# A change to a kernel

A Trainium2 kernel in Tile for eight cores. Each change is traced through the code before it is run; then its result is given, and at the end why.

## The inputs

From the reference program:

~~~python
D_MODEL = 2048
BATCH = 1
SEQ = 256
DEPTH = 1
HEAD_DIM = 128
MIX_WIDTH = D_MODEL
NSA_HEADS = MIX_WIDTH // 2 // HEAD_DIM
NSA_KV_GROUPS = 2
NSA_HPG = NSA_HEADS // NSA_KV_GROUPS
MOBA_HEADS = MIX_WIDTH // 2 // HEAD_DIM
CMP_LEN = 32
CMP_STRIDE = 16
CMP_HIDDEN = HEAD_DIM
SEL_LEN = 64
SEL_TOPK = 16
WINDOW = 512
MOBA_BLOCK = 256
MOBA_TOPK = 3
D_FF = 4 * D_MODEL
ROPE_THETA = 10000.0
EPS = 1e-6
NSA_Q_CHUNK = 64
MOBA_Q_CHUNK = 16
NSA_Q_W = NSA_HEADS * HEAD_DIM
NSA_KV_W = NSA_KV_GROUPS * HEAD_DIM
NSA_GATE_W = 3 * NSA_HEADS
MOBA_W = MOBA_HEADS * HEAD_DIM
IN_WIDTHS = (NSA_Q_W,) + (NSA_KV_W,) * 6 + (NSA_GATE_W, MOBA_W, MOBA_W, MOBA_W)
IN_COLS = sum(IN_WIDTHS)
kernel_name = 'hymba_nsa_moba_sandwich_adaln_block'
_drawn_inputs = setup_float32
def setup_float32(seed: int = 0) -> dict:
    key = jax.random.key(0)
    ks = jax.random.split(key, 18)
    nrm = lambda k, shape, s: jax.random.normal(k, shape, jnp.float32) * s
    L = DEPTH
    return {
        'x': nrm(ks[0], (BATCH, SEQ, D_MODEL), 1.0),
        'c': nrm(ks[1], (BATCH, D_MODEL), 1.0),
        'w_ada': nrm(ks[2], (L, D_MODEL, 6 * D_MODEL), 0.5 * D_MODEL ** -0.5),
        'b_ada': nrm(ks[3], (L, 6 * D_MODEL), 0.01),
        'pre_norm_mix': 1.0 + nrm(ks[4], (L, D_MODEL), 0.05),
        'post_norm_mix': 1.0 + nrm(ks[5], (L, D_MODEL), 0.05),
        'w_in': nrm(ks[6], (L, D_MODEL, IN_COLS), D_MODEL ** -0.5),
        'cmp_k_pos': nrm(ks[7], (L, CMP_LEN, HEAD_DIM), 0.1),
        'cmp_k_w1': nrm(ks[8], (L, CMP_LEN * HEAD_DIM, CMP_HIDDEN), (CMP_LEN * HEAD_DIM) ** -0.5),
        'cmp_k_w2': nrm(ks[9], (L, CMP_HIDDEN, HEAD_DIM), CMP_HIDDEN ** -0.5),
        'cmp_v_pos': nrm(ks[10], (L, CMP_LEN, HEAD_DIM), 0.1),
        'cmp_v_w1': nrm(ks[11], (L, CMP_LEN * HEAD_DIM, CMP_HIDDEN), (CMP_LEN * HEAD_DIM) ** -0.5),
        'cmp_v_w2': nrm(ks[12], (L, CMP_HIDDEN, HEAD_DIM), CMP_HIDDEN ** -0.5),
        'w_o': nrm(ks[13], (L, MIX_WIDTH, D_MODEL), MIX_WIDTH ** -0.5),
        'pre_norm_ffn': 1.0 + nrm(ks[14], (L, D_MODEL), 0.05),
        'post_norm_ffn': 1.0 + nrm(ks[15], (L, D_MODEL), 0.05),
        'w_up': nrm(ks[16], (L, D_MODEL, D_FF), D_MODEL ** -0.5),
        'w_down': nrm(ks[17], (L, D_FF, D_MODEL), D_FF ** -0.5),
    }
def setup_float32(seed=0):
    import zlib
    import numpy as np
    out = dict(_drawn_inputs(seed))
    spreads = {}
    factors = {'b_ada': 3.394,
     'pre_norm_mix': 4.004,
     'post_norm_mix': 3.463,
     'cmp_k_pos': 8.0,
     'cmp_v_pos': 9.184,
     'pre_norm_ffn': 3.57,
     'post_norm_ffn': 3.918}
    for name, (base, spread) in spreads.items():
        noise = np.random.default_rng([zlib.crc32(name.encode()), seed]).standard_normal(out[name].shape)
        drawn = base * np.exp(spread * noise) if base else spread * noise
        out[name] = __import__('jax').numpy.asarray(drawn.astype(out[name].dtype))
    for name, factor in factors.items():
        out[name] = (out[name] * factor).astype(out[name].dtype)
    return out
def setup_inputs():
    return {k: jnp.asarray(v).astype(jnp.bfloat16) for k, v in setup_float32(0).items()}
~~~

## The kernel

This version passes the check below. Parts that the changes do not touch are left out, as marked.

~~~python
import math
import ml_dtypes
import numpy as np
import concourse.bass as bass
from concourse import mybir
from concourse.libnrt import (
    TRN2_NUM_CORES_PER_NODE as NODE,
    PhysicalAddress,
    get_dma_mask_from_physical,
    logical_to_physical_core_id,
)
from concourse.kernels.custom_comms.operand import DstId, remote_transfer
BF = mybir.dt.bfloat16
# ... lines 14 to 18 left out
D = 2048
T = 256
DH = 128
EPS = 1e-6
NEG = -1e30
INV_RT_D = 1.0 / math.sqrt(D)
# ... lines 25 to 28 left out
def _routes(logical, node4, dsts, per):
    src = logical_to_physical_core_id(logical, node4, trn_type="TRN2")
# ... lines 31 to 33 left out
    for d, dst in sorted(cand, key=lambda c: get_dma_mask_from_physical(src, c[1]).bit_count()):
        free = get_dma_mask_from_physical(src, dst) & ~taken
# ... lines 36 to 40 left out
        out.append((d, DstId(rid=pa.rid, pnc=pa.pnc), mask))
    return out
def _tables():
# ... lines 44 to 48 left out
    sc = DH ** -0.5
    rope = np.concatenate([cos, sin], 1).astype(np.float32)
    role = np.zeros((2, 128, 6), np.float32)
    role[0] = [1, 0, sc, 0, 0, 1]
    role[1] = [0, 1, 1, 0, sc, 0]
    p = np.arange(128)
    ident = np.eye(128)
# ... lines 56 to 61 left out
    cb = np.concatenate([ident, mask, cm.reshape(128, 32), tok], 1).astype(ml_dtypes.bfloat16)
    bones = (p[:, None] // 8 == p[None, :] // 8).astype(np.float32)
    return rope, role, cb, bones
def kernel(tc, ins, outs):
# ... lines 66 to 70 left out
    dep = mybir.DependencyInfo(mybir.DependencyClass.Sync, mybir.DependencyReason.DATA)
    chain = []
    window = [3]
    held = []
    def load(dst, src, small=False):
        h = nc.sync.dma_start(out=dst, in_=src)
        if small:
            return h
        if len(chain) >= window[0]:
            tc.add_manual_dep(h.ins, chain[-window[0]].ins.name, dep, reason="load window")
        while held:
            tc.add_manual_dep(h.ins, held.pop().ins.name, dep, reason="an exchange goes first")
        chain.append(h)
        return h
    with (
        tc.sbuf_pool(name="w", bufs=1) as wp,
        tc.sbuf_pool(name="a", bufs=1) as ap,
        tc.sbuf_pool(name="tmp", bufs=2) as tp,
        tc.sbuf_pool(name="w8", bufs=12) as w8,
        tc.psum_pool(name="pm", bufs=3) as pm,
        tc.psum_pool(name="pss", bufs=3) as ps_s,
        tc.psum_pool(name="pst", bufs=2) as ps_t,
    ):
# ... lines 94 to 97 left out
        kvr = ap.tile([128, 6, 272], BF, name="kvr")
        qkr = ap.tile([128, 4, 256], BF, name="qkr")
        call = ap.tile([128, 8, 32], F32, name="call")
        orx = [[ap.tile([128, 1024], BF, name=f"orx{h}{q}") for q in range(2)] for h in range(2)]
        hrx = [ap.tile([128, 8, 16, 16], BF, name=f"hrx{h}") for h in range(2)]
        drx = [[ap.tile([128, n], BF, name=f"drx{h}{q}") for q, n in enumerate(w_)]
               for h, w_ in enumerate([[1024, 1024], [1024, 512, 512]])]
        frx = [ap.tile([128, 8, 256], BF, name=f"frx{h}") for h in range(2)]
        shared = [modall, modall2, modall3, modall4, kvr, qkr, call, *orx[0], *orx[1], *hrx, *drx[0], *drx[1], *frx]
# ... lines 107 to 113 left out
        def vload(dst, n, key):
            nc.sync.dma_start(out=dst[16 * n:16 * n + 16, :], in_=ins[key][0].rearrange("(k f) -> k f", k=16))
        vec1 = wp.tile([32, 128], BF, name="vec1")
        vec2 = wp.tile([48, 128], BF, name="vec2")
        x = w8.tile([128, 2, D], BF, name="w8")
        load(x[:, 0], ins["x"][0, 0:128, :])
# ... lines 120 to 123 left out
        load(x[:, 1], ins["x"][0, 128:256, :])
        ident = cb[:, 0:128]
# ... lines 126 to 132 left out
        nc.sync.dma_start(out=brow[:], in_=ins["b_ada"][0:1, :].rearrange("o (j c) -> o j c", j=6)[:, :, bass.ds(pid * 256, 256)])
        wada = {}
        def load_ada(j):
            wada[j] = w8.tile([128, 16, 256], BF, name="w8")
            v = ins["w_ada"][0, :, bass.ds(pid * 256 + 2048 * j, 256)].rearrange("(k p) c -> p k c", p=128)
            for q in range(2):
# ... lines 139 to 149 stand in the diff
        hT = w8.tile([128, 16, T], BF, name="w8")
        load_in(0, 0)
        wu, wd = [], []
        wuv = ins["w_up"][0].rearrange("(k p) c -> p k c", p=128)
        wdv = ins["w_down"][0].rearrange("(k p) c -> p k c", p=128)
        def load_up(n):
            m, q = divmod(n, 2)
            if q == 0:
                wu.append(w8.tile([128, 16, 256], BF, name="w8"))
            load(wu[m][:, 8 * q:8 * q + 8], wuv[:, 8 * q:8 * q + 8, 256 * m:256 * m + 256])
        def load_down():
            n = len(wd)
            w = w8.tile([128, 8, 512], BF, name="w8")
            wd.append(w)
# ... lines 164 to 168 left out
        ):
# ... lines 170 to 182 left out
            def inv_sqrt(dst, src):
                lg = tp.tile([128, 1], F32, name="lg")
                nc.scalar.activation(lg[:], src, AF.Ln, bias=eps[:])
                nc.scalar.activation(dst, lg[:], AF.Exp, scale=-0.5)
            def gather(dst, src):
                sem = next(sems)
                inc = cc.remote_dma_broadcast_einops(dst, src, remote_sem=sem, repeat="R p f -> S p R f")
                cc.wait_inc(sem, inc, acquire=[dst])
            def alltoall(dst, src):
                sem = next(sems)
                inc = cc.remote_dma_broadcast_einops(dst, src, remote_sem=sem, rearrange="R (S t) f -> S (R t) f",
# ... lines 194 to 199 left out
            for q in range(2):
                sqx = tp.tile([128, D], BF, name="osrc")
                nc.scalar.activation(sqx[:], x[:, q], AF.Square, scale=INV_RT_D, accum_out=ss[:, q:q + 1])
                inv_sqrt(rstd[:, q:q + 1], ss[:, q:q + 1])
                nc.vector.tensor_scalar(diag[:, q], ident, rstd[:, q:q + 1], None, op0=ALU.mult)
            pv = ps_t.tile([128, 32], BF, name="pt")
            nc.tensor.transpose(pv[:], vec1[:], ident[0:32, 0:32])
            px = {}
            for q in range(2):
                for g in range(2):
                    px[q, g] = (ps_s.tile([128, 8, 128], BF, name="sc") if q and g else pm.tile([128, 8, 128], BF, name="mm"))
                    for k in range(8):
                        nc.tensor.transpose(px[q, g][:, k], x[:, q, 1024 * g + 128 * k:1024 * g + 128 * k + 128], ident)
# ... lines 213 to 216 left out
            nc.scalar.activation(ec[:], vt[:, 0:16], AF.Exp, scale=-1.0)
            nc.vector.tensor_scalar(ec[:], ec[:], 1.0, None, op0=ALU.add)
            nc.vector.reciprocal(ec[:], ec[:])
            sil = ap.tile([128, 16], BF, name="sil")
            nc.vector.tensor_mul(sil[:], ec[:], vt[:, 0:16])
            for q in range(2):
                pb_ = ps_t.tile([128, 128], F32, name="pt")
                nc.tensor.matmul(pb_[:], lhsT=ones[:], rhs=diag[:, q], start=True, stop=True)
                nc.scalar.copy(rstdB[:, q], pb_[:])
# ... lines 226 to 231 stand in the diff
                    for i in range(2):
                        c = 2 * n + i
                        nc.tensor.matmul(pa[:, c:c + 1], lhsT=brow[0:1, j, 128 * i:128 * i + 128],
                                         rhs=one[0:1, 0:1], start=True, stop=False)
                        for k in range(16):
                            nc.tensor.matmul(pa[:, c:c + 1], lhsT=wada[j][:, k, 128 * i:128 * i + 128],
                                             rhs=sil[:, k:k + 1], start=False, stop=(k == 15))
                return nc.scalar.copy(ms, pa[:, 0:2 * len(js)])
# ... lines 240 to 245 stand in the diff
            load(rope[:], rope_d[:, :])
            role = wp.tile([128, 6], F32, name="role")
            load(role[:], role_d[bass.ds(par, 1), :, :].rearrange("o p c -> p (o c)"), small=True)
# ... lines 249 to 258 stand in the diff
            for k in range(16):
                a_, b_ = am[:, k // 2, k % 2:k % 2 + 1], modall[:, k // 2, k % 2:k % 2 + 1]
                if k % 3 == 1:
                    nc.scalar.activation(hT[:, k], xsT[k // 8][:, k % 8], AF.Identity, scale=a_, bias=b_)
                else:
                    nc.vector.tensor_scalar(hT[:, k], xsT[k // 8][:, k % 8], a_, b_, op0=ALU.mult, op1=ALU.add)
            rtab = []
            for s in range(3):
                rt = wp.tile([128, 2, 256], F32, name=f"rtab{s}")
                nc.gpsimd.tensor_scalar(rt[:, 0], rope[:, 0:256], role[:, 2 * s:2 * s + 1], role[:, 2 * s + 1:2 * s + 2],
# ... lines 269 to 278 stand in the diff
                        nc.tensor.matmul(pc[:], lhsT=wc[s][:, k, 128 * i:128 * i + 128], rhs=hT[:, k],
                                         start=(k == 0), stop=(k == 15))
                    half = tp.tile([128, 256], F32, name="half")
                    nc.scalar.copy(half[0:64], pc[64:128])
                    nc.scalar.copy(half[64:128], pc[0:64])
                    t1 = tp.tile([128, 256], F32, name="t1")
# ... lines 285 to 290 stand in the diff
                if sent:
                    slot, counts, src = sent[0]
                    if counts[r]:
                        cc.wait_inc(slot, counts[r], acquire_for_writing=[src], block_collective=True)
            def arms():
                for arm in tc.SwitchCoreId([ENG.Pool], n=4 * NODE):
# ... lines 297 to 299 left out
            def send(s):
                y = ys[s]
                sem, mine = next(sems), next(sems)
                for arm, r in arms():
                    if s == 0:
                        if r < 6:
                            cc.remote_dma_fused([
                                remote_transfer(dst_ids=[did], dma_engine_mask=m, remote_sem=sem.sem,
                                                src=y[:, d // 4], dst=kvr[:, r, 0:256])
                                for d, did, m in _routes(arm.logical, arm.node_id_4 & 1, list(range(8)), 2)], local_sem=mine)
                    else:
                        slot = (r & 1) + 2 * (s - 1)
                        cc.remote_dma_fused([
                            remote_transfer(dst_ids=[did], dma_engine_mask=m, remote_sem=sem.sem,
                                            src=y[:, d & 1], dst=qkr[:, slot])
                            for d, did, m in _routes(arm.logical, arm.node_id_4 & 1, [r & 6, r | 1], 8)], local_sem=mine)
                sent[:] = [(mine, [16 if s or r < 6 else 0 for r in range(8)], y[:])]
                cc.wait_inc(sem, 12 if s == 0 else 16, acquire=[kvr[:] if s == 0 else qkr[:, 2 * s - 2:2 * s]],
                            expected_ns=2000)
            held.append(project(0))
            send(0)
            cw1 = wp.tile([128, 2, 8, 128], BF, name="cw1")
            cw2 = wp.tile([128, 2, 128], BF, name="cw2")
# ... lines 323 to 332 stand in the diff
                for q in range(2):
                    nc.tensor.transpose(pvt[:, q], srcv[:, 128 * q:128 * q + 128], ident)
                nc.scalar.copy(V[b][:], pvt[:])
            qn, qm = qkr[:, 3], qkr[:, 0]
            keys = [kvr[:, 2], kvr[:, 4], qkr[:, 1]]
            kc = ap.tile([128, 16], BF, name="kc")
            vc = ap.tile([16, 128], BF, name="vc")
            nm = [ap.tile([128, 4], F32, name=f"nm{h}") for h in range(2)]
            sm = [ap.tile([128, 4], F32, name=f"sm{h}") for h in range(2)]
            nm3 = ap.tile([128, 2], F32, name="nm3")
            sm3 = ap.tile([128, 2], F32, name="sm3")
            place, P, PT = {}, {}, {}
# ... lines 345 to 348 left out
            def score(h, b, where):
                w = 128 * (h + 1)
                qs = slice(128 * h, 128 * h + 128)
                place[h, b] = where
                if b < 3:
                    nc.tensor.matmul(where, lhsT=(qm if b == 2 else qn)[:, qs], rhs=keys[b][:, 0:w], start=True, stop=False)
                    nc.tensor.matmul(where[:, w - 128:w], lhsT=ident, rhs=cmask, start=False, stop=True)
                else:
                    nc.tensor.matmul(where, lhsT=qn[:, qs], rhs=kc[:], start=True, stop=False)
                    nc.tensor.matmul(where, lhsT=ident, rhs=kmask[:, h], start=False, stop=True)
            def lows(dst, src):
                nc.vector.tensor_reduce(dst, src, AX.X, ALU.max, negate=True)
            def power(h, b):
                if b < 3:
                    n_, s_ = nm[h][:, b:b + 1], sm[h][:, b:b + 1]
                else:
                    n_, s_ = nm3[:, h:h + 1], sm3[:, h:h + 1]
                nc.scalar.activation(P[h, b][:], place[h, b], AF.Exp, bias=n_, accum_out=s_)
            def weigh(h, b):
                p_ = P[h, b][:]
                if b == 2:
                    nc.vector.tensor_scalar(p_, p_, sm[h][:, 2:3], None, op0=ALU.mult)
                elif b == 3:
                    nc.vector.tensor_scalar(p_, p_, sm3[:, h:h + 1], gt[:, h, 0:1], op0=ALU.mult, op1=ALU.mult)
                else:
                    nc.vector.tensor_scalar(p_, p_, sm[h][:, b:b + 1], gt[:, h, b + 1:b + 2], op0=ALU.mult, op1=ALU.mult)
            def flip(h, b):
                pT = ps_t.tile([128, h + 1, 128], BF, name="pt")
                if b == 3:
                    nc.tensor.transpose(pT[0:16, 0], P[h, b][:], ident)
                    nc.vector.tensor_copy(PT[h, b][0:16, 0], pT[0:16, 0])
                    return
                for k in range(h + 1):
                    nc.tensor.transpose(pT[:, k], P[h, b][:, 128 * k:128 * k + 128], ident)
                if b == 0:
                    nc.scalar.copy(PT[h, b][:], pT[:])
                else:
                    nc.vector.tensor_copy(PT[h, b][:], pT[:])
            def mix(h):
                pn = ps_t.tile([128, 2, 128], F32, name="pt")
                for k in range(h + 1):
                    nc.tensor.matmul(pn[:, 1], lhsT=V[2][:, k], rhs=PT[h, 2][:, k], start=(k == 0), stop=(k == h))
                for b in range(2):
                    for k in range(h + 1):
                        nc.tensor.matmul(pn[:, 0], lhsT=V[b][:, k], rhs=PT[h, b][:, k], start=(b == 0 and k == 0), stop=False)
                nc.tensor.matmul(pn[:, 0], lhsT=vc[:], rhs=PT[h, 3][0:16, 0], start=False, stop=True)
                oT = ap.tile([128, 2, 128], BF, name=f"oT{h}")
                nc.vector.tensor_copy(oT[:], pn[:])
                return oT
            def out_proj(h, oT, osrc, n):
                pw = pm.tile([128, 512], F32, name="mm")
                for s in range(2):
                    nc.tensor.matmul(pw[:], lhsT=oT[:, s], rhs=wo[:, s, 512 * n:512 * n + 512],
                                     start=(s == 0), stop=(s == 1))
                if n % 2:
                    nc.scalar.copy(osrc[:, 512 * n:512 * n + 512], pw[:])
                    alltoall(orx[h][n // 2][:], osrc[:, 1024 * (n // 2):1024 * (n // 2) + 1024])
                else:
                    nc.vector.tensor_copy(osrc[:, 512 * n:512 * n + 512], pw[:])
            wo = w8.tile([128, 2, D], BF, name="w8")
            def load_wo(s):
                load(wo[:, s], ins["w_o"][0, bass.ds(pid * 128 + 1024 * s, 128), :])
# ... lines 411 to 415 left out
            def rows(vec, name):
                pr_ = ps_t.tile([128, 2, 128], BF, name="pt")
                vb = vec.rearrange("p (c i) -> p i c", i=2)
                wide = ap.tile([128, 2, 16, 8], BF, name=name + "w")
                for i in range(2):
                    nc.vector.tensor_copy(wide[:, i], vb[:, i].unsqueeze(1).broadcast_to([128, 16, 8]))
                    nc.tensor.transpose(pr_[:, i], wide[:, i].rearrange("p t c -> p (t c)"), ident)
# ... lines 423 to 432 stand in the diff
                jk = tp.tile([128, 256], F32, name="jk")
                sq = ap.tile([128, 1], F32, name=name)
                nc.scalar.activation(jk[:], src, AF.Square, scale=INV_RT_D, accum_out=sq[:])
                return sq
            def across(sq, name):
                pq = ps_t.tile([128, 1], F32, name="pt")
                nc.tensor.matmul(pq[:], lhsT=bones[:], rhs=sq[:], start=True, stop=True)
                rs = ap.tile([128, 1], F32, name=name)
                inv_sqrt(rs[:], pq[:])
# ... lines 442 to 466 stand in the diff
                                     af[:].unsqueeze(3).broadcast_to([128, 8, 2, 16]))
                done = nc.vector.tensor_add(hsrc[:], v1[:], modall4[:, :, 0:2].unsqueeze(3).broadcast_to([128, 8, 2, 16]))
# ... lines 469 to 477 stand in the diff
                nc.tensor.transpose(pp[:], cpos[:], ident[0:16, 0:16])
                posT = ap.tile([128, 2, 8], BF, name="posT")
                nc.vector.tensor_copy(posT[:], pp[:].rearrange("p (s l) -> p s l", s=2))
# ... lines 481 to 494 stand in the diff
                bones = wp.tile([128, 128], F32, name="bones")
                load(bones[:], bones_d[:, :], small=True)
                xown = wp.tile([128, 2, 256], BF, name="xown")
# ... lines 498 to 613 stand in the diff
            pus = {}
            def up(h, m):
                if m % 4 == 0:
                    pus[h] = pm.tile([128, 4, 128], F32, name="mm")
                pu = pus[h]
                for k in range(16):
                    nc.tensor.matmul(pu[:, m % 4].rearrange("p (r t) -> p r t", r=8),
                                     lhsT=wu[m // 2][:, k, 128 * (m % 2):128 * (m % 2) + 128], rhs=hrx[h][:, :, k],
                                     start=(k == 0), stop=(k == 15))
                if m % 4 == 3:
# ... lines 624 to 643 stand in the diff
                pd = pm.tile([128, 512], F32, name="mm")
                for m in range(8):
                    nc.tensor.matmul(pd[:], lhsT=fT[h][:, m], rhs=wd[n][:, m], start=(m == 0), stop=(m == 7))
                to = dsrc[h][:, 512 * n:512 * n + 512]
                if n == 3:
                    nc.vector.tensor_copy(to[:, 0:256], pd[:, 0:256])
                    done = nc.scalar.copy(to[:, 256:512], pd[:, 256:512])
                else:
                    done = nc.scalar.copy(to, pd[:]) if n % 2 else nc.vector.tensor_copy(to, pd[:])
                if h == 1 and n >= 2:
                    alltoall(drx[h][n - 1][:], to)
                elif n % 2:
                    alltoall(drx[h][n // 2][:], dsrc[h][:, 512 * n - 512:512 * n + 512])
                return done
# ... lines 658 to 669 stand in the diff
                for arm, r in arms():
                    cc.remote_dma_fused([
                        remote_transfer(dst_ids=[did], dma_engine_mask=m, remote_sem=sem.sem,
                                        src=fsrc[:], dst=frx[h][:, r])
                        for d, did, m in _routes(arm.logical, arm.node_id_4 & 1, [0], 8)], local_sem=mine)
                    if r == 0:
                        cc.wait_inc(sem, 64, acquire=[frx[h][:]], expected_ns=2000)
# ... lines 677 to 686 stand in the diff
                down(0, n)
            ms3 = ap.tile([128, 2], F32, name="ms3")
            ada([5], ms3[:])
            gather(modall3[:], ms3[:])
            gfT = ap.tile([128, 8, 2], F32, name="gfT")
# ... lines 692 to 695 left out
            gpf = rows(gfT[:].rearrange("p r i -> p (r i)"), "gpf")
            next(f0)
            down(1, 2)
            next(f0)
            last.append(down(1, 3))
            next(f0)
            next(f1)
            next(f1)
            next(f1)
~~~

## The check

Each version is built for the chip and then run in the instruction-level simulator with its race detector on. The run must end, and the outputs must be finite and agree with the reference within bounds. A version can fail by a data race, a semaphore race, a deadlock, NaN or inf, wrong values, a read of memory that it has not written, or a refusal by the build. The simulator fills memory that was never written with NaN and refuses most reads of bytes that still belong to an earlier tile. Tile gives a tile its slot at its first write; tiles of one tag take their slots in the order in which the code first writes them, while other ready work may be reordered; a deadlock over slots is found when the kernel is built.

## Change 1, to the kernel above

~~~diff
--- before.py
+++ after.py
@@ -139,11 +139,11 @@
                 load(wada[j][:, 8 * q:8 * q + 8], v[:, 8 * q:8 * q + 8])
         load_ada(0)
         load_ada(1)
-        wc = []
+        wc = {}
         offs = [pid * 256 + KV0, par * 1024 + pair * 256 + QM0, ((pid + 1) & 1) * VM0 + pair * 256]
         def load_in(s, q):
             if q == 0:
-                wc.append(w8.tile([128, 16, 256], BF, name="w8"))
+                wc[s] = w8.tile([128, 16, 256], BF, name="w8")
             v = ins["w_in"][0, :, bass.ds(offs[s], 256)].rearrange("(k p) c -> p k c", p=128)
             load(wc[s][:, 8 * q:8 * q + 8], v[:, 8 * q:8 * q + 8])
         xsT = [w8.tile([128, 8, T], F32, name="w8") for _ in range(2)]
@@ -226,6 +226,11 @@
                 for g in range(2):
                     nc.vector.tensor_mul(xsT[g][:, :, 128 * q:128 * q + 128], px[q, g][:],
                                          rstdB[:, q].unsqueeze(1).broadcast_to([128, 8, 128]))
+            def warm(src, widths):
+                for w_ in widths:
+                    scratch = pm.tile([128, 512], F32, name="mm")
+                    nc.tensor.matmul(scratch[:, 0:w_], lhsT=ident, rhs=src[:].rearrange("p a b -> p (a b)")[:, 0:w_],
+                                     start=True, stop=True)
             def ada(js, ms):
                 pa = ps_t.tile([128, 8], F32, name="pt")
                 for n, j in enumerate(js):
@@ -240,6 +245,7 @@
             ms1 = ap.tile([128, 4], F32, name="ms1")
             got = ada([0, 1], ms1[:])
             gather(modall[:], ms1[:])
+            warm(x, [512] * 4 + [384])
             held.append(got)
             load_in(0, 1)
             rope = wp.tile([128, 512], F32, name="rope")
@@ -249,10 +255,10 @@
             cpos = wp.tile([16, 128], BF, name="cpos")
             for s, n in enumerate("kv"):
                 load(cpos[8 * s:8 * s + 8, :], ins[f"cmp_{n}_pos"][0, bass.ds(quad * 8, 8), :], small=True)
+            load_in(2, 0)
+            load_in(2, 1)
             load_in(1, 0)
             load_in(1, 1)
-            load_in(2, 0)
-            load_in(2, 1)
             am = ap.tile([128, 8, 2], F32, name="am")
             nc.vector.scalar_tensor_tensor(am[:], modall[:, :, 2:4], 1.0, pre_m.rearrange("p (r i) -> p r i", i=2),
                                            op0=ALU.add, op1=ALU.mult)
@@ -269,10 +275,10 @@
                                         op0=ALU.mult, op1=ALU.add)
                 nc.gpsimd.tensor_scalar(rt[:, 1], rope[:, 256:512], role[:, 2 * s:2 * s + 1], None, op0=ALU.mult)
                 rtab.append(rt)
-            ys = []
-            def project(s):
+            ys = {}
+            def project(s, between=None):
                 y = ap.tile([128, 2, 256], BF, name=f"prj{s}")
-                ys.append(y)
+                ys[s] = y
                 for i in range(2):
                     pc = pm.tile([128, 256], F32, name="mm")
                     for k in range(16):
@@ -285,6 +291,8 @@
                     nc.vector.tensor_mul(t1[:], pc[:], rtab[s][:, 0])
                     nc.vector.tensor_mul(half[:], half[:], rtab[s][:, 1])
                     done = nc.vector.tensor_add(y[:, i], t1[:], half[:])
+                    if between and i == 0:
+                        between()
                 return done
             sent = []
             def settle(r):
@@ -323,10 +331,10 @@
             for s, n in enumerate("kv"):
                 load(cw2[:, s], ins[f"cmp_{n}_w2"][0], small=True)
                 load(cw1[:, s], ins[f"cmp_{n}_w1"][0, bass.ds(quad * 1024, 1024), :].rearrange("(l p) c -> p l c", p=128))
+            held.append(project(2))
+            send(2)
             wg = wp.tile([128, 16, 3], BF, name="wg")
             load(wg[:], ins["w_in"][0, :, bass.ds(pid * 3 + GATE0, 3)].rearrange("(k p) c -> p k c", p=128))
-            project(1)
-            send(1)
             V = [ap.tile([128, 2, 128], BF, name=f"V{b}") for b in range(3)]
             def values(b, srcv):
                 pvt = ps_t.tile([128, 2, 128], BF, name="pt")
@@ -423,10 +431,11 @@
                 r_ = ap.tile([128, 256], F32, name=name)
                 nc.scalar.copy(r_[:], pr_[:].rearrange("p i f -> p (i f)"))
                 return r_
-            def fold(parts):
-                pf = ps_s.tile([128, 256], F32, name="sc")
+            def fold(parts, pf=None, only=None):
+                if pf is None:
+                    pf = ps_s.tile([128, 256], F32, name="sc")
                 cols = [p_[:, 256 * c:256 * c + 256] for p_ in parts for c in range(p_.shape[1] // 256)]
-                for c in range(8):
+                for c in only or range(8):
                     nc.tensor.matmul(pf[:], lhsT=sel[:, c], rhs=cols[c], start=(c == 0), stop=(c == 7))
                 return pf
             def sumsq(src, name):
@@ -442,25 +451,44 @@
                 return rs
             gpT = ap.tile([128, 8, 2], F32, name="gpT")
             af = ap.tile([128, 8, 2], F32, name="af")
-            gpm = None
             x2 = [ap.tile([128, 256], F32, name=f"x2{h}") for h in range(2)]
+            st = [ap.tile([128, 4], F32, name=f"st{h}") for h in range(2)]
+            pfs = {}
+            def own_square(h):
+                jk = tp.tile([128, 256], F32, name="jk")
+                nc.scalar.activation(jk[:], xown[:, h], AF.Square, scale=INV_RT_D, accum_out=st[h][:, 3:4])
             def post(h):
-                pf = fold(orx[h])
-                sq = sumsq(pf[:], f"sa{h}")
+                fold(orx[h], pfs[h], range(4, 8))
                 yield
-                r1 = across(sq, f"r1{h}")
-                t_ = tp.tile([128, 256], F32, name="pn")
-                nc.vector.scalar_tensor_tensor(t_[:], pf[:], r1[:], gpm[:], op0=ALU.mult, op1=ALU.mult)
-                nc.vector.tensor_add(x2[h][:], t_[:], xown[:, h])
-                sq = sumsq(x2[h][:], f"sb{h}")
+                pf = pfs[h]
+                u = tp.tile([128, 256], F32, name="pn")
+                jk = tp.tile([128, 256], F32, name="jk")
+                nc.vector.tensor_mul(u[:], pf[:], gpm[:])
+                nc.scalar.activation(jk[:], pf[:], AF.Square, scale=INV_RT_D, accum_out=st[h][:, 0:1])
+                jk2 = tp.tile([128, 256], F32, name="jk2")
+                nc.vector.tensor_tensor_reduce(jk2[:], u[:], xown[:, h], 2.0 / D, 0.0, ALU.mult, ALU.add, st[h][:, 1:2])
+                jk = tp.tile([128, 256], F32, name="jk")
+                nc.scalar.activation(jk[:], u[:], AF.Square, scale=INV_RT_D, accum_out=st[h][:, 2:3])
+                pq = ps_t.tile([128, 4], F32, name="pt")
+                nc.tensor.matmul(pq[:], lhsT=bones[:], rhs=st[h][:], start=True, stop=True)
                 yield
-                r2 = across(sq, f"r2{h}")
-                u = tp.tile([128, 256], BF, name="u")
-                nc.vector.tensor_scalar(u[:], x2[h][:], r2[:], None, op0=ALU.mult)
+                r1 = ap.tile([128, 1], F32, name=f"r1{h}")
+                inv_sqrt(r1[:], pq[:, 0:1])
+                q4 = ap.tile([128, 4], F32, name=f"q4{h}")
+                nc.vector.tensor_copy(q4[:], pq[:])
+                m = ap.tile([128, 1], F32, name=f"m{h}")
+                nc.vector.tensor_scalar(m[:], q4[:, 2:3], r1[:], q4[:, 1:2], op0=ALU.mult, op1=ALU.add)
+                nc.vector.tensor_scalar(m[:], m[:], r1[:], q4[:, 3:4], op0=ALU.mult, op1=ALU.add)
+                nc.vector.tensor_scalar(m[:], m[:], 0.0, None, op0=ALU.max)
+                r2 = ap.tile([128, 1], F32, name=f"r2{h}")
+                inv_sqrt(r2[:], m[:])
+                nc.vector.scalar_tensor_tensor(x2[h][:], u[:], r1[:], xown[:, h], op0=ALU.mult, op1=ALU.add)
+                ub = tp.tile([128, 256], BF, name="u")
+                nc.vector.tensor_scalar(ub[:], x2[h][:], r2[:], None, op0=ALU.mult)
                 yield
                 pu = ps_t.tile([128, 2, 16, 8], BF, name="pt")
                 for i in range(2):
-                    nc.tensor.transpose(pu[:, i].rearrange("p t c -> p (t c)"), u[:, 128 * i:128 * i + 128], ident)
+                    nc.tensor.transpose(pu[:, i].rearrange("p t c -> p (t c)"), ub[:, 128 * i:128 * i + 128], ident)
                 v1 = tp.tile([128, 8, 2, 16], F32, name="v1")
                 hsrc = ap.tile([128, 8, 2, 16], BF, name=f"hsrc{h}")
                 nc.vector.tensor_mul(v1[:], pu[:].rearrange("p i t c -> p c i t"),
@@ -469,9 +497,7 @@
                 gather(hrx[h][:].rearrange("p r k t -> p r (k t)"), hsrc[:].rearrange("p c i t -> p (c i t)"))
                 yield done
             def busy(n):
-                for _ in range(n):
-                    scratch = pm.tile([128, 512], F32, name="mm")
-                    nc.tensor.matmul(scratch[:], lhsT=ident, rhs=hT[:, 0:2].rearrange("p k t -> p (k t)"), start=True, stop=True)
+                warm(hT, [512] * n)
             hands = tc.manual_schedule(engines={ENG.DVE, ENG.Activation})
             with hands:
                 pp = pm.tile([128, 16], BF, name="mm")
@@ -481,14 +507,14 @@
                 blk = ap.tile([128, 2, 8, 15], BF, name="blk")
                 win = kvr[:, 0:2, bass.ds(vq * 8, 240)].rearrange("p s (i l) -> p s l i", l=16)[:, :, 0:8, :]
                 nc.vector.tensor_add(blk[:], win, posT[:].unsqueeze(3).broadcast_to([128, 2, 8, 15]))
-                held.append(project(2))
+                held.append(project(1))
                 pk = pm.tile([128, 2, 16], F32, name="mm")
                 for s in range(2):
                     for l in range(8):
                         nc.tensor.matmul(pk[:, s, 0:15], lhsT=cw1[:, s, l], rhs=blk[:, s, l], start=(l == 0), stop=(l == 7))
                 held.append(nc.scalar.copy(csrc[:, :, 0:15], pk[:, :, 0:15]))
                 gather(call[:], csrc[:].rearrange("p s i -> p (s i)"))
-                send(2)
+                send(1)
                 load_wo(1)
                 for n, key in enumerate(["post_norm_mix", "pre_norm_ffn", "post_norm_ffn"]):
                     vload(vec2, n, key)
@@ -498,116 +524,123 @@
                 for h in range(2):
                     load(xown[:, h], ins["x"][0, bass.ds(pid * 16 + 128 * h, 16), :].rearrange("t (c f) -> (t c) f", c=8),
                          small=True)
+                window[0] = 2
                 load_ada(2)
                 load_ada(3)
                 load_ada(4)
-                load_up(0)
-                s0 = ps_s.tile([128, 3, 128], F32, name="sc")
+                s0 = ps_s.tile([128, 288], F32, name="sc")
                 s1 = ps_s.tile([128, 2, 256], F32, name="sc")
-                s2 = ps_s.tile([128, 288], F32, name="sc")
-                score(0, 2, s0[:, 2])
-                score(1, 2, s2[:, 0:256])
+                s2 = ps_s.tile([128, 384], F32, name="sc")
+                values(0, kvr[:, 3])
+                values(1, kvr[:, 5])
+                values(2, qkr[:, 2])
+                for b in range(2):
+                    score(0, b, s0[:, 128 * b:128 * b + 128])
+                for b in range(2):
+                    score(1, b, s1[:, b])
                 pg = pm.tile([128, 2, 4], F32, name="mm")
                 for q in range(2):
                     for k in range(16):
                         nc.tensor.matmul(pg[:, q, 0:3], lhsT=hT[:, k, 128 * q:128 * q + 128], rhs=wg[:, k],
                                          start=(k == 0), stop=(k == 15))
-                lows(nm[0][:, 2:3], place[0, 2])
-                power(0, 2)
-                lows(nm[1][:, 2:3], place[1, 2])
-                power(1, 2)
+                gt = ap.tile([128, 2, 4], F32, name="gt")
                 hid = ap.tile([128, 32], F32, name="hid")
+                eh = ap.tile([128, 32], F32, name="eh")
+                hb = ap.tile([128, 2, 16], BF, name="hb")
+                lows(nm[0][:, 0:2], s0[:, 0:256].rearrange("p (b k) -> p b k", b=2))
+                power(0, 0)
+                nc.scalar.activation(gt[:, :, 0:3], pg[:, :, 0:3], AF.Exp, scale=-1.0)
+                power(0, 1)
                 nc.vector.tensor_reduce(hid[:], call[:, bass.ds(vg, 4), :].rearrange("p r f -> p f r"), AX.X, ALU.add)
-                eh = ap.tile([128, 32], F32, name="eh")
                 nc.scalar.activation(eh[:], hid[:], AF.Exp, scale=-1.0)
-                gt = ap.tile([128, 2, 4], F32, name="gt")
-                nc.scalar.activation(gt[:, :, 0:3], pg[:, :, 0:3], AF.Exp, scale=-1.0)
-                values(0, kvr[:, 3])
-                values(1, kvr[:, 5])
-                nc.vector.reciprocal(sm[0][:, 2:3], sm[0][:, 2:3])
-                weigh(0, 2)
-                hb = ap.tile([128, 2, 16], BF, name="hb")
+                nc.vector.tensor_scalar(gt[:, :, 0:3], gt[:, :, 0:3], 1.0, None, op0=ALU.add)
+                nc.vector.reciprocal(gt[:, :, 0:3], gt[:, :, 0:3])
+                lows(nm[1][:, 0:2], s1[:])
+                power(1, 0)
+                power(1, 1)
                 nc.vector.tensor_scalar(eh[:], eh[:], 1.0, None, op0=ALU.add)
                 nc.vector.reciprocal(eh[:], eh[:])
                 nc.vector.tensor_mul(hb[:].rearrange("p s i -> p (s i)"), eh[:], hid[:])
-                nc.vector.reciprocal(sm[1][:, 2:3], sm[1][:, 2:3])
-                weigh(1, 2)
-                nc.vector.tensor_scalar(gt[:, :, 0:3], gt[:, :, 0:3], 1.0, None, op0=ALU.add)
-                nc.vector.reciprocal(gt[:, :, 0:3], gt[:, :, 0:3])
-                busy(4)
-                for b in range(2):
-                    score(0, b, s0[:, b])
-                for b in range(2):
-                    score(1, b, s1[:, b])
                 pcv = pm.tile([128, 256], F32, name="mm")
                 nc.tensor.matmul(pcv[:, 0:16], lhsT=cw2[:, 0], rhs=hb[:, 0], start=True, stop=True)
                 nc.tensor.matmul(pcv[0:16, 128:256], lhsT=hb[:, 1], rhs=cw2[:, 1], start=True, stop=True)
-                lows(nm[0][:, 0:2], s0[:, 0:2])
-                power(0, 0)
-                power(0, 1)
+                nc.vector.reciprocal(sm[0][:, 0:2], sm[0][:, 0:2])
+                weigh(0, 0)
                 nc.vector.tensor_copy(kc[:], pcv[:, 0:16])
+                nc.scalar.copy(vc[:], pcv[0:16, 128:256])
+                weigh(0, 1)
+                score(0, 2, s2[:, 0:128])
+                score(1, 2, s2[:, 128:384])
                 for h in range(2):
-                    score(h, 3, s2[:, 256 + 16 * h:272 + 16 * h])
-                flip(0, 2)
-                values(2, qkr[:, 2])
-                lows(nm3[:], s2[:, 256:288].rearrange("p (h i) -> p h i", h=2))
+                    score(h, 3, s0[:, 256 + 16 * h:272 + 16 * h])
+                flip(0, 0)
+                flip(0, 1)
+                lows(nm[0][:, 2:3], place[0, 2])
+                power(0, 2)
+                lows(nm3[:], s0[:, 256:288].rearrange("p (h i) -> p h i", h=2))
                 nc.vector.tensor_scalar(nm3[:], nm3[:], 1e20, None, op0=ALU.min)
                 power(0, 3)
                 power(1, 3)
-                busy(4)
-                nc.vector.reciprocal(sm[0][:, 0:2], sm[0][:, 0:2])
-                weigh(0, 0)
-                weigh(0, 1)
-                nc.vector.tensor_copy(vc[:], pcv[0:16, 128:256])
-                flip(0, 0)
-                flip(0, 1)
+                lows(nm[1][:, 2:3], place[1, 2])
+                power(1, 2)
+                nc.vector.reciprocal(sm[0][:, 2:3], sm[0][:, 2:3])
+                weigh(0, 2)
+                flip(0, 2)
                 nc.vector.tensor_scalar(sm3[:], sm3[:], 1e-30, None, op0=ALU.max)
                 nc.vector.reciprocal(sm3[:], sm3[:])
                 weigh(0, 3)
                 flip(0, 3)
-                lows(nm[1][:, 0:2], s1[:])
-                power(1, 0)
-                power(1, 1)
-                busy(2)
-                oT0 = mix(0)
-                osrc = [tp.tile([128, D], BF, name="osrc") for _ in range(2)]
-                flip(1, 2)
-                out_proj(0, oT0, osrc[0], 0)
-                nc.vector.reciprocal(sm[1][:, 0:2], sm[1][:, 0:2])
+                nc.vector.reciprocal(sm[1][:], sm[1][:])
                 weigh(1, 0)
                 weigh(1, 1)
-                weigh(1, 3)
-                out_proj(0, oT0, osrc[0], 1)
+                oT0 = mix(0)
                 flip(1, 0)
                 flip(1, 1)
+                osrc = [tp.tile([128, D], BF, name="osrc") for _ in range(2)]
+                out_proj(0, oT0, osrc[0], 0)
+                weigh(1, 3)
+                weigh(1, 2)
+                out_proj(0, oT0, osrc[0], 1)
                 flip(1, 3)
+                flip(1, 2)
                 out_proj(0, oT0, osrc[0], 2)
                 oT1 = mix(1)
                 out_proj(0, oT0, osrc[0], 3)
                 ada([2], ms2[:])
                 gather(modall2[:], ms2[:])
-                for n in range(4):
-                    out_proj(1, oT1, osrc[1], n)
                 pv2 = ps_t.tile([128, 48], BF, name="pt")
                 nc.tensor.transpose(pv2[:], vec2[:], ident[0:48, 0:48])
                 nc.vector.tensor_copy(vt2[:], pv2[:])
+                own_square(0)
+                own_square(1)
+                for n in range(4):
+                    out_proj(1, oT1, osrc[1], n)
                 nc.vector.tensor_mul(gpT[:], modall2[:], post_m)
+                gpm = rows(gpT[:].rearrange("p r i -> p (r i)"), "gpm")
                 p0, p1 = post(0), post(1)
+                for h in range(2):
+                    pfs[h] = ps_s.tile([128, 256], F32, name="sc")
+                fold(orx[0], pfs[0], range(4))
                 next(p0)
-                gpm = rows(gpT[:].rearrange("p r i -> p (r i)"), "gpm")
                 ada([3], ms4[:, 0:2])
+                next(p0)
+                fold(orx[1], pfs[1], range(4))
+                next(p1)
                 held.append(ada([4], ms4[:, 2:4]))
                 gather(modall4[:], ms4[:])
+                window[0] = 3
+                load_up(0)
                 load_up(1)
                 next(p0)
-                busy(4)
-                next(p0)
-                busy(4)
+                next(p1)
                 nc.vector.scalar_tensor_tensor(af[:], modall4[:, :, 2:4], 1.0, pre_f, op0=ALU.add, op1=ALU.mult)
                 held.append(next(p0))
                 next(p1)
+                busy(4)
+                held.append(next(p1))
                 for n in range(2, 8):
                     load_up(n)
+                busy(3)
             for _ in range(4):
                 load_down()
             fT = [ap.tile([128, 8, 128], BF, name=f"fT{h}") for h in range(2)]
@@ -624,20 +657,9 @@
                     rl = tp.tile([128, 4, 128], F32, name="rl")
                     nc.scalar.activation(rl[:], pu[:], AF.Relu)
                     nc.vector.tensor_mul(fT[h][:, m - 3:m + 1], rl[:], rl[:])
-            up(0, 0)
-            next(p1)
-            up(0, 1)
-            next(p1)
-            up(0, 2)
-            next(p1)
-            for m in range(3, 6):
-                up(0, m)
-            for m in range(4):
-                up(1, m)
-            for m in range(6, 8):
-                up(0, m)
-            for m in range(4, 8):
-                up(1, m)
+            for h, m in [(0, 0), (0, 1), (0, 2), (0, 3), (1, 0), (1, 1), (1, 2), (1, 3),
+                         (0, 4), (0, 5), (0, 6), (0, 7), (1, 4), (1, 5), (1, 6), (1, 7)]:
+                up(h, m)
             load_ada(5)
             dsrc = [tp.tile([128, D], BF, name="osrc") for h in range(2)]
             def down(h, n):
@@ -658,12 +680,12 @@
             def final(h):
                 pf = fold(drx[h])
                 sq = sumsq(pf[:], f"sd{h}")
+                t_ = tp.tile([128, 256], F32, name="pn")
+                nc.vector.tensor_mul(t_[:], pf[:], gpf[:])
                 yield
                 r3 = across(sq, f"r3{h}")
-                t_ = tp.tile([128, 256], F32, name="pn")
-                nc.vector.scalar_tensor_tensor(t_[:], pf[:], r3[:], gpf[:], op0=ALU.mult, op1=ALU.mult)
                 fsrc = ap.tile([128, 256], BF, name=f"fsrc{h}")
-                nc.vector.tensor_add(fsrc[:], t_[:], x2[h][:])
+                nc.vector.scalar_tensor_tensor(fsrc[:], t_[:], r3[:], x2[h][:], op0=ALU.mult, op1=ALU.add)
                 yield
                 sem = next(sems)
                 mine = next(sems)
@@ -677,10 +699,10 @@
                     if h == 1:
                         cc.wait_inc(mine, 8, acquire_for_writing=[fsrc[:]], block_collective=True)
                 sent[:] = [(mine, [8] * 8, fsrc[:])]
-                st = nc.sync.dma_start(
+                put = nc.sync.dma_start(
                     out=out[0, 128 * h:128 * h + 128, :].rearrange("(r t) (c f) -> (t c) r f", r=8, c=8),
                     in_=frx[h][:])
-                tc.add_manual_dep(st.ins, last[0].ins.name, dep, reason="the last exchange goes first")
+                tc.add_manual_dep(put.ins, last[0].ins.name, dep, reason="the last exchange goes first")
                 yield
             last = []
             for n in range(4):
~~~

### Trace

1. Hunks in order.
- `wc`/`ys` become dicts keyed by `s`.
- `warm(src, widths)` is new: matmuls into `pm` scratch, with a call on `x` after the first gather.
- Input loads go 2 then 1. `project` gains `between`. `project(2)`/`send(2)` come before `project(1)`/`send(1)`.
- `fold` takes a target bank and a column range. `post` is rebuilt around `st`, `q4`, `m` and the new tag `jk2`.
- `busy` calls `warm`.
- The attention block is reordered: `s0` is 288 wide, `s2` 384, and the reciprocals are regrouped.
- `window[0]` goes to 2 and back to 3. `load_up(0)` moves later.
- `post` for half 1 finishes inside the manual schedule. The `up` order becomes a list.
- `final` multiplies by `gpf` earlier. `st` there is renamed `put`.

2. Dicts and exchange order. `load_in(2, 0)` sets `wc[2]`; `project(2)` reads `wc[2]` and sets `ys[2]`; `send(2)` reads `ys[2]`. For s=2, `slot = (r & 1) + 2` gives 2 or 3 and the wait acquires `qkr[:, 2:4]`; for s=1 it gives 0 or 1 and acquires `qkr[:, 0:2]`. Each send draws its own `sem, mine`, and the number of draws is unchanged. The readers `qn = qkr[:, 3]`, `values(2, qkr[:, 2])`, `qm = qkr[:, 0]` and `keys[2]` all stand after both sends. The names agree.

3. Could `held` close a cycle with the loads? `held.append(project(2))` makes the `wg` load wait on `project(2)`, which needs `wc[2]`, `hT` and `rtab[2]`; the loads of `wc[2]` and `rope` are written earlier. `load_wo(1)` waits on `project(1)` and the `csrc` copy, whose `wc[1]`, `cw1` and `cpos` are also loaded earlier. `load_up(0)` now waits on `ada([4])`, and `load_ada(4)` precedes it. Every edge points backward.

4. `w8` slots, in order of first write as far as printed: x, wada0, wada1, wc0, xsT0, xsT1, wc2, wc1, hT, wo, wada2, wada3 make 12. wada4 is the 13th and can take a slot released early: the last readers of wada0 and wada1 are in `ada([0, 1], ...)`, that of x is `warm(x, ...)`. wu0, wu1, wu2, wu3 and the four `wd` tiles can use the others of these and the slots of wc0, xsT, wc2, wc1, wada2 and wada3. hT is held to `busy(3)`, which needs none of the later loads. No slot waits on its own reader.

5. `warm` shapes: `x` flattened is [128, 4096], the slice is at most 512 columns, the scratch is one 2 KiB bank, and `ident` is [128,128]. The scratch has no reader and frees after its matmul. That is legal.

6. Split fold. `fold(orx[0], pfs[0], range(4))` issues c=0..3 with `start` true only at c=0; `next(p0)` issues c=4..7 into the same tile with `stop` at 7. `pfs[0]` and `pfs[1]` are separate `sc` tiles, so no second start falls in an open group's bank. With three `sc` slots and s0, s1, s2 all finished with by the powers, the slots come free.

7. Generators. `post` yields after the fold, after `pq`, after `ub`, and with `done`. p0 is advanced four times, the last under `held.append(next(p0))`; p1 is likewise advanced four times, ending in `held.append(next(p1))`. `gpm` is assigned before the second advance of either. All four columns of `st[h]` are written before `rhs=st[h][:]`: column 3 by `own_square`, 0 and 2 by Square, 1 by `tensor_tensor_reduce`.

8. Algebra of `m`: q4[2]·r1 + q4[1], times r1, plus q4[3] equals r1²·mean(u²) + 2·r1·mean(u·x) + mean(x²), which is the mean square of `u*r1 + xown`. The factor `2.0 / D` supplies the cross term. `inv_sqrt` adds eps. The values agree.

9. `pt` slots: `pq` of p0 lives across `ada([4])`, which uses the second slot; ACT copies `ada([4])` out before it reads `pq`. p1's `pq` follows p0's reads, and `pu` of p0 takes the other slot. There is no cycle under the fixed ACT/DVE order.

10. Banks of the scores. `s0` at 288 fp32 is 1152 bytes, `s1` 2048, `s2` 1536; each fits one bank. Does a later `score(h, 3, s0[:, 256+...])` disturb `s0[:, 0:256]`? The Trainium skill's page "PSUM — Partial Sum Buffer" states that a first matmul clears written-bits, not data, and the b=0 and b=1 groups are closed by then. Their readers `lows` and `power` precede the new write, and the same-tile dependency orders them.

11. Now the reciprocals. Half 0 writes `sm[0][:, 0:2]` after `power(0, 0)` and `power(0, 1)`, then `sm[0][:, 2:3]` after `power(0, 2)`. For half 1 the two old calls, on `sm[1][:, 2:3]` and `sm[1][:, 0:2]`, are gone and one stands instead: `nc.vector.reciprocal(sm[1][:], sm[1][:])`. The tile is `ap.tile([128, 4], F32, name=f"sm{h}")`, so this reads columns 0, 1, 2 and 3.

12. Who writes column 3? `power(h, b)` uses `sm[h][:, b:b + 1]` only for `b < 3`; b=3 goes to `sm3[:, h:h + 1]`. So `power(1, 0)`, `power(1, 1)` and `power(1, 2)` fill columns 0, 1 and 2. No printed line writes `sm[1][:, 3:4]`: no memset and no accumulator. Lines 345 to 348 are left out, right after `place, P, PT = {}, {}, {}`; no printed line fills `P` or `PT` either. On the printed lines, column 3 is unwritten when the reciprocal reads it. The old code never read it, since each call was cut to written columns.

13. Does the read harm the result? `weigh(1, b)` takes only columns 0..2, so a NaN in column 3 would not reach the output. The read itself remains: 128 partitions × 4 bytes of a tile never written, on every core and every schedule.

14. Remaining places. The readers of `gt` (`weigh`) come after its reciprocal. `vc` is copied by ACT before `mix(0)`. `weigh(1, 2)` follows the reciprocal. `final` reads `gpf` in the first `next(f0)`, just after `gpf = rows(...)`. The listed `up` order keeps m%4 groups whole per half: (0,0..3), (1,0..3), (0,4..7), (1,4..7), so each `pus[h]` is drained before its next allocation.

15. Weighing. Exchanges, slots, banks and algebra hold on the printed code. The one fault is the full-width reciprocal of `sm[1]`, reading a column that `power` never fills. It is met in the attention block, before any output, on every schedule, and would show as a read of unwritten memory, with NaN in that column as the nearest other label. The forecast is a failure by an uninitialised read, subject only to a memset in the unseen lines.

Verdict before the run: it reads memory that it has not written, or goes out of bounds (chance of passing: 10 in 100).

### Result

The version read memory that it had not written, or went out of bounds.

~~~text
concourse.bass_interp.WorkerFailure: Worker process crashed during simulation: 1 (exit code 1), 6 (exit code 1), 8 (exit code 1)
Worker 1 raised RuntimeError: Attempt to read data for sbuf tensor sm1_1784 (id: 84) accessed memory that's partially uninitialized
(The other workers' errors are in this exception's `raised`, and on stderr.)
~~~

## Why change 1 failed

Another version passed the same check. Against the failing version:

~~~diff
--- before.py
+++ after.py
@@ -590,7 +590,7 @@
                 nc.vector.reciprocal(sm3[:], sm3[:])
                 weigh(0, 3)
                 flip(0, 3)
-                nc.vector.reciprocal(sm[1][:], sm[1][:])
+                nc.vector.reciprocal(sm[1][:, 0:3], sm[1][:, 0:3])
                 weigh(1, 0)
                 weigh(1, 1)
                 oT0 = mix(0)
~~~

The message names tensor `sm1_1784` as partially uninitialized, which is the tile `sm[1]`, declared `ap.tile([128, 4], F32, name=f"sm{h}")`. Before the reciprocal, its only printed writer is `power`, through `accum_out=s_`: for `b < 3` that is `sm[h][:, b:b + 1]`, while b=3 goes to `sm3[:, h:h + 1]`. So `power(1, 0)`, `power(1, 1)` and `power(1, 2)` fill columns 0, 1 and 2, and column 3 stays unwritten.

Change 1 merged the two half-1 reciprocals, which had covered `2:3` and `0:2`, into `nc.vector.reciprocal(sm[1][:], sm[1][:])`. That reads all four columns, 128 × 4 bytes of them never written, and the simulator stops there.

The deciding rule, that a read of unwritten memory is refused, comes from the statement of the check and the message. The repair narrows both operands to `0:3`, exactly the written columns, so it removes the read itself and does not merely silence the check.

On a chip only the checker's objection would remain, by the code: `weigh(1, b)` takes columns 0 to 2 as per-partition scalars and no printed line uses column 3. The reciprocal is elementwise, so the stray value stays in column 3. Not run.

The trace in hindsight. The forecast was right, and for the real cause. Steps 11 and 12 decided it: the operand is 4 wide and `power` writes 3 columns. Step 13 rightly found that the result is not harmed.

Step 12 left open whether lines 345 to 348 write column 3; the message, together with the pass of the version cut to `0:3`, settles that they do not. Its words "No printed line writes `sm[1][:, 3:4]`" hold for the lines before the reciprocal, which itself writes that column, but only from the value that it has read. Step 4 rested on printed allocations only, and steps 3 and 9 on tracing by hand; the passing version keeps those places, so the build found no deadlock there. Step 15's "NaN in that column" was only an alternative label. No second fault was named.

To carry over. When several sliced operations on a small tile are merged into one over the whole tile, list the writer of every column and compare with the declared width; a spare column that no slice ever touched becomes an unwritten read.
